# A change to a kernel

A Trainium2 kernel in raw Bass. Each change is traced through the code before it is run; then its result is given, and at the end why.

## The inputs

From the reference program:

~~~python
D_MODEL = 1024
BATCH = 1
SEQ = 1024
DEPTH = 1
DEC_BATCH = 8
DEC_SEQ = 16
PAST_LEN = 512
CHUNK = 64
Q_BLOCK = 128
EPS = 1e-6
D_FF = 2816
MLA_HEADS = 8
Q_LORA = 384
KV_LORA = 256
NOPE_DIM = 64
ROPE_DIM = 32
MLA_V_DIM = 64
ROPE_THETA = 10000.0
FOX_HEADS = 8
FOX_HEAD_DIM = 64
FOX_W = FOX_HEADS * FOX_HEAD_DIM
MIX_W = MLA_HEADS * MLA_V_DIM + FOX_W
IN_COLS = Q_LORA + KV_LORA + ROPE_DIM + 3 * FOX_W + FOX_HEADS
kernel_name = "mla_fox_macaron_streaming_step"
_drawn_inputs = setup_inputs
def setup_inputs(seed: int = 0) -> dict:
    key = jax.random.key(seed)
    ks = jax.random.split(key, 32)
    f32 = jnp.float32
    def nrm(k, shape, scale=1.0):
        return jax.random.normal(k, shape, f32) * scale
    def gain(k, n):
        return 1.0 + 0.02 * jax.random.normal(k, (DEPTH, n), f32)
    return {
        "x_prompt": nrm(ks[0], (BATCH, SEQ, D_MODEL)),
        "x_sample": nrm(ks[1], (DEC_BATCH, DEC_SEQ, D_MODEL)),
        "cache_mla_ckv": nrm(ks[2], (DEPTH, DEC_BATCH, PAST_LEN, KV_LORA)),
        "cache_mla_krope": nrm(ks[3], (DEPTH, DEC_BATCH, PAST_LEN, ROPE_DIM)),
        "cache_fox_k": nrm(ks[4], (DEPTH, DEC_BATCH, PAST_LEN, FOX_HEADS, FOX_HEAD_DIM)),
        "cache_fox_v": nrm(ks[5], (DEPTH, DEC_BATCH, PAST_LEN, FOX_HEADS, FOX_HEAD_DIM)),
        "cache_fox_logf": jax.nn.log_sigmoid(3.0 + nrm(ks[6], (DEPTH, DEC_BATCH, PAST_LEN, FOX_HEADS))),
        "g_ffn1_pre": gain(ks[7], D_MODEL),
        "g_ffn1_post": gain(ks[8], D_MODEL),
        "w_ffn1_gu": nrm(ks[9], (DEPTH, D_MODEL, 2 * D_FF), D_MODEL ** -0.5),
        "w_ffn1_down": nrm(ks[10], (DEPTH, D_FF, D_MODEL), D_FF ** -0.5),
        "g_mix_pre": gain(ks[11], D_MODEL),
        "g_mix_post": gain(ks[12], D_MODEL),
        "w_in": nrm(ks[13], (DEPTH, D_MODEL, IN_COLS), D_MODEL ** -0.5),
        "b_forget": 3.0 + 0.1 * nrm(ks[14], (DEPTH, FOX_HEADS)),
        "g_q_latent": gain(ks[15], Q_LORA),
        "w_q_up": nrm(ks[16], (DEPTH, Q_LORA, MLA_HEADS * (NOPE_DIM + ROPE_DIM)), Q_LORA ** -0.5),
        "g_kv_latent": gain(ks[17], KV_LORA),
        "w_kv_up": nrm(ks[18], (DEPTH, KV_LORA, MLA_HEADS * (NOPE_DIM + MLA_V_DIM)), KV_LORA ** -0.5),
        "w_out": nrm(ks[19], (DEPTH, MIX_W, D_MODEL), MIX_W ** -0.5),
        "g_ffn2_pre": gain(ks[20], D_MODEL),
        "g_ffn2_post": gain(ks[21], D_MODEL),
        "w_ffn2_gu": nrm(ks[22], (DEPTH, D_MODEL, 2 * D_FF), D_MODEL ** -0.5),
        "w_ffn2_down": nrm(ks[23], (DEPTH, D_FF, D_MODEL), D_FF ** -0.5),
    }
def setup_inputs(seed=0):
    import zlib
    import numpy as np
    out = dict(_drawn_inputs(seed))
    spreads = {}
    factors = {'g_ffn1_pre': 3.283,
     'g_ffn1_post': 4.945,
     'g_mix_post': 11.92,
     'g_q_latent': 8.0,
     'g_kv_latent': 3.02,
     'g_ffn2_pre': 21.505,
     'g_ffn2_post': 34.792,
     'cache_fox_logf': 4.089}
    for name, (base, spread) in spreads.items():
        noise = np.random.default_rng([zlib.crc32(name.encode()), seed]).standard_normal(out[name].shape)
        drawn = base * np.exp(spread * noise) if base else spread * noise
        out[name] = __import__('jax').numpy.asarray(drawn.astype(out[name].dtype))
    for name, factor in factors.items():
        out[name] = (out[name] * factor).astype(out[name].dtype)
    return out
~~~

## The kernel

This version passes the check below. Parts that the changes do not touch are left out, as marked.

~~~python
import numpy as np
import concourse.bass as bass
from concourse import mybir
from contextlib import ExitStack
F32, F32R, BF16 = mybir.dt.float32, mybir.dt.float32r, mybir.dt.bfloat16
ACT, ALU, AX = mybir.ActivationFunctionType, mybir.AluOpType, mybir.AxisListType
P = 128
D = 1024
KD = D // P
SEQ, DECB, DECT, PAST = 1024, 8, 16, 512
T = SEQ + DECB * DECT
TT = T // P
PT = SEQ // P
# ... lines 14 to 30 left out
    def sb(self, name, shape, dt=F32):
        return self.ctx.enter_context(self.nc.sbuf_tensor(f"{self.tag}_{name}", shape, dt))
    def ps(self, name, shape, dt=F32):
        return self.ctx.enter_context(self.nc.psum_tensor(f"{self.tag}_{name}", shape, dt))
    def sem(self, name):
        self.sems.append(self.ctx.enter_context(self.nc.semaphore(f"{self.tag}_{name}")))
        return self.sems[-1]
# ... lines 38 to 47 left out
        self.nc, self.tag, self.at, self.end = nc, tag, start, start + size
# ... lines 49 to 54 left out
class Boundary:
    def __init__(self, k, name, acc, acc_ready, ident, post, pre, buffers, flips, turned, groups=(TT,), order=tuple(range(TT))):
        self.acc, self.acc_ready, self.ident, self.turned = acc, acc_ready, ident, turned
        self.post, self.pre, self.flips = post, pre, flips
# ... lines 59 to 61 left out
        self.at = []
# ... lines 63 to 72 left out
        self.by_dve = 0 if pre is not None else 2
        self.summed, self.stored, self.flipped, self.hi_ok, self.lo_ok = [k.sem(f"{name}_{n}") for n in ("summed", "stored", "flipped", "hi_ok", "lo_ok")]
# ... lines 75 to 88 left out
    def load_and_store(self, sp, end=TT, start=0):
# ... lines 90 to 121 left out
    def act(self, act, s):
        self.act_norm(act, s)
        if self.pre is not None and self.tile(s, self.lag + 1) is not None:
# ... lines 125 to 133 left out
    def dve_norm(self, dve, s, low=None):
# ... lines 135 to 143 left out
        for m, t in self.stages(s):
# ... lines 145 to 149 left out
            dst = self.normed_rows[t % 2] if m else self.row(t)
# ... lines 151 to 173 left out
QL, KVL, ROPE, NOPE, VD = 384, 256, 32, 64, 64
H = 8
FW = H * 64
# ... lines 177 to 180 left out
QC, KC = QL // P, KVL // P
# ... lines 182 to 184 left out
        at = 0
# ... lines 186 to 201 left out
        self.both = [(cq, QL, gq_bc[:, :]), (ckv, KVL, gkv_bc[:, :])]
# ... lines 203 to 205 left out
class InputProjection:
# ... lines 207 to 209 left out
    R = 3
# ... lines 211 to 213 left out
        self.xT_hi, self.xT_lo, self.fox_rows, self.cq, self.ckv, self.gate = xT_hi, xT_lo, fox_rows, cq, ckv, gate
        self.w_at = [first_in] + [[k.sem(f"in_w_at{n}{h}") for h in range(2)] for n in range(1, self.NG)]
        self.hi_ok, self.lo_ok, self.piece_used, self.tile_ok, self.taken = [k.sem(f"in_{n}") for n in ("hi_ok", "lo_ok", "piece_used", "tile_ok", "taken")]
# ... lines 217 to 219 left out
    def load_latent(self, sp, m):
# ... lines 221 to 225 left out
        raw, hi, lo, source = self.latent.weights[m]
        sp.dma_start(raw, source).then_inc(self.raw_in, 16)
    def latent_high(self, act, m):
        raw, hi, lo, source = self.latent.weights[m]
        act.wait_ge(self.raw_in, 16 * (len(self.latent.consts) + m + 1))
        act.activation(hi, raw, ACT.Copy).then_inc(self.wide_hi, 1)
    def latent_low(self, dve, m):
        raw, hi, lo, source = self.latent.weights[m]
# ... lines 234 to 236 left out
        t, at = self.order[j], self.latent
        act.wait_ge(self.taken, (self.NG - 1) * TT + j + 1)
        for m, (rows, w, gain) in enumerate(at.both):
# ... lines 240 to 245 left out
        t, at = self.order[j], self.latent
        dve.wait_ge(self.squared, 2 * j + 2)
        for m, (rows, w, gain) in enumerate(at.both):
# ... lines 249 to 254 left out
        for m, (rows, w, gain) in enumerate(at.both):
# ... lines 256 to 368 left out
def feed_forward(nc, tag, ident, acc, acc_at, xT_hi, xT_lo, folded, a_rows, s_rows, t_rows, w_gu, w_down, gu_raw, gu_in, rows_of, entry_pre, exit_post, exit_pre, load_next, follow):
    with Tools(nc, tag) as k:
# ... lines 371 to 393 left out
        bank = k.ps("bank", [P, 8, HALF])
# ... lines 395 to 400 left out
        dn_hi_ok, a_hi_ok, dn_lo_ok, a_lo_ok, eaten, down_ready, taken = [
# ... lines 402 to 421 left out
        if rows_of:
            near = region("near", FFN_AT + KD * 2 * P * 4, KD * 2 * P * 4)
            rows = [near.take("row3", [P, D])[:, :]]
            entry_gain = near.take("entry_gain", [P, D])[:, :]
            last = region("last", slot_at + 7 * 4096 + 6912 + 2304 + 4608, 3 * D * 4)
            rows = [last.take(f"row{n}", [P, D])[:, :] for n in range(3)] + rows
# ... lines 428 to 431 left out
            entry_gain_in, squared, mean_ok, root_ok, rstd_ok, normed, flipped, turned_ok = [
# ... lines 433 to 453 left out
        after = follow(k, lambda j: bank[:, (3, 0, 4)[j % 3], :]) if follow is not None else None
        with k.block() as block:
            @block.sync
            def _(sp):
# ... lines 458 to 460 left out
                def store(at):
                    sp.wait_ge(prod_ok, at.count(4, 4))
                    src = a_st[at.b][:, :].rearrange("p (h n) -> p h n", h=2)
                    dst = a_rows[bass.ds(at.count(P, 0), P), :]
# ... lines 465 to 477 left out
                def down(n):
# ... lines 479 to 488 left out
                    rows = i * P
# ... lines 490 to 723 left out
            def _(dve):
# ... lines 725 to 760 left out
                def product(at, c, half):
                    col = half * TH + c * CW[0]
                    if c == 0 and half == 1 and not (isinstance(at.i, int) and at.count(1, 0) < 2):
                        dve.wait_ge(s_stored, at.like(64, 0))
                    if half:
                        dve.wait_ge(up2_ok, at.count(2, c + 1))
                        dve.wait_ge(silu2_ok, at.count(2, c + 1))
                    else:
                        dve.wait_ge(read[P_24], at.count(2, c + 1))
                        dve.wait_ge(silu1_ok, at.count(2, c + 1))
                    up, gate = (u4, gate2) if half else (u2, gate1)
                    dve.tensor_tensor(a_st[at.b][:, col:col + CW[c]], up[c][:, :], gate[c][:, :], ALU.mult).then_inc(prod_ok, 1)
# ... lines 773 to 949 left out
            def _(pe):
                def product(at, n, c, ready):
                    ready(n, c)
                    for kk in range(KH):
                        last = split_product(pe, place_of(n, c), w_hi[n][:, kk, :], w_lo[n][:, kk, :],
                                             folded.moving(folded.hi[n], c, kk), folded.moving(folded.lo[n], c, kk), kk == 0, kk == KH - 1)
                    last.then_inc(made[n], 1)
                def weights_ready(at):
                    def ready(n, c):
# ... lines 959 to 1062 left out
def latents(nc, tag, ident, cq, ckv, gate, latent, b_forget, cos_sin, q_rows, kv_rows, region, krope, logf, ckv_out, krope_out, logf_out):
    R = 3
    HQ = H * QW // 2
    with Tools(nc, tag) as k:
# ... lines 1067 to 1074 left out
        flip = k.ps("flip", [P, 4, HALF])
        prod = k.ps("prod", [P, 4, HALF])
        consts_in, flipped, hi_ok, lo_ok, made, taken, rotated, roped = [
# ... lines 1078 to 1081 left out
        both = ((cq, QL, cqT_hi, cqT_lo, QC), (ckv, KVL, ckvT_hi, ckvT_lo, KC))
# ... lines 1083 to 1193 left out
KROWS = NM + PT
# ... lines 1195 to 1208 left out
def prompt_attention(nc, tag, ident, ident_bf, mask_bf, spin_cols, kdim, scale, loaded, load_count, stage_head, stage_ops, v_of, o_rows, o_at, load_next, stacked=False):
    with Tools(nc, tag) as k:
# ... lines 1211 to 1232 left out
        staged = k.sem("staged")
# ... lines 1234 to 1240 left out
        s_ready = k.sem("s_ready")
# ... lines 1242 to 1255 left out
        with k.block() as block:
# ... lines 1257 to 1322 left out
            def _(dve):
                def preparation(n, b, step):
                    for r in PREP_AT.get(step, ()):
                        _, hi, lo = prep_parts(b, r)
                        dve.wait_ge(prep_hi, n * PREP + (r + 1))
                        rows = 64 if stacked else kdim
# ... lines 1329 to 1356 left out
                def clear(b):
                    if stacked:
                        return clear_stacked(b)
                    for x in (qT_hi, qT_lo, kT_lo, kT_hi):
                        rows = slice(kdim // 32 * 32, KROWS)
# ... lines 1362 to 1469 left out
def mla_prompt(nc, ident, ident_bf, mask_bf, spin_cols, q_rows, kv_rows, krope, o_rows, load_next):
    def stage(pool, n, q_st, k_st, done):
        pool.tensor_copy(q_st[:, :, :], q_rows[:, 0:PT, bass.ds(n * QW, QW)]).then_inc(done, 1)
        pool.tensor_copy(k_st[:, :, 0:NOPE], kv_rows[:, :, bass.ds(n * (NOPE + VD), NOPE)]).then_inc(done, 1)
# ... lines 1474 to 1477 left out
def load_fox_rows(sp, fox_rows, rows, loaded):
    for n in range(3):
        sp.dma_start(rows[n][:, :, :], fox_rows[n, 0:SEQ, :].rearrange("(t p) n -> p t n", p=P)).then_inc(loaded, 16)
def fox_prompt(nc, ident, ident_bf, mask_bf, spin_cols, tri, ones, logf, rows, loaded, o_rows, load_next):
    scale = 64 ** -0.5
    with Tools(nc, "decay") as k:
        q_decay = k.sb("q_decay", [P, PT, H, 2])
        k_decay = k.sb("k_decay", [P, PT, H, 2])
        with Tools(nc, "cumsum") as c:
            within = c.ps("within", [P, PT, H])
            totals = c.ps("totals", [P, PT, H])
            cum = c.sb("cum", [P, PT, H])
            cum_hi = c.sb("cum_hi", [P, PT, H], F32R)
            cum_lo = c.sb("cum_lo", [P, PT, H])
            before = c.sb("before", [P, PT, H])
            summed, step = c.sem("summed"), c.sem("step")
            with k.block() as block:
# ... lines 1495 to 1500 left out
                def _(dve):
# ... lines 1502 to 1507 left out
                    dve.tensor_tensor(cum[:, :, :], within[:, :, :], before[:, :, :], ALU.add).then_inc(step, 1)
                    dve.wait_ge(step, PT + 1)
                    dve.tensor_copy(cum_hi[:, :, :], cum[:, :, :]).then_inc(step, 1)
                    dve.wait_ge(step, PT + 2)
                    dve.tensor_tensor(cum_lo[:, :, :], cum[:, :, :], plain(cum_hi[:, :, :]), ALU.subtract).then_inc(step, 1)
# ... lines 1513 to 1516 left out
        def stage(pool, n, q_st, k_st, done):
            pool.tensor_copy(q_st[:, :, 0:64], rows[0][:, :, bass.ds(n * 64, 64)]).then_inc(done, 1)
            pool.tensor_copy(q_st[:, :, 72:74].unsqueeze(2), q_decay[:, :, bass.ds(n, 1), :]).then_inc(done, 1)
            pool.memset(q_st[:, :, 74:76], 1 / scale).then_inc(done, 1)
            pool.tensor_copy(k_st[:, :, 0:64], rows[1][:, :, bass.ds(n * 64, 64)]).then_inc(done, 1)
            pool.memset(k_st[:, :, 72:74], 1.0).then_inc(done, 1)
            pool.tensor_copy(k_st[:, :, 74:76].unsqueeze(2), k_decay[:, :, bass.ds(n, 1), :]).then_inc(done, 1)
# ... lines 1524 to 1526 left out
NEW = DECT
CK = PAST // P
KEYS = PAST + NEW
PAIR = 2 * NEW
BH = DECB * H
assert BH == 64 and H * NEW == P and PAST % 64 == 0 and NEW <= 64
def load_setup_rows(sp, cache_logf, fox_rows, ckv_out, krope_out, w_kv_up, logf_out, s, rows_in):
    tail = slice(SEQ, T)
    for dst, src in ((s["logs_in"][:, :, :, :], cache_logf.rearrange("b (p r) h -> p b r h", r=CK)), (s["fq"][:, :], fox_rows[0, tail, :]),
# ... lines 1536 to 1538 left out
        sp.dma_start(dst, src).then_inc(rows_in, 16)
def load_keys(sp, at, kr, fk, cache_krope, cache_fk, loaded):
    for dst, src in ((kr, cache_krope), (fk, cache_fk)):
        sp.dma_start(dst[:, :, :], cache_rows(src, at)).then_inc(loaded, 16)
def cache_rows(src, at):
    return src[at, :, :].rearrange("b (p r) n -> p (b r) n", r=CK)
def sample_setup(nc, ident, q_sample, select, rows_in, load_first_keys, s):
    with Tools(nc, "setup") as k:
        logs_r = k.sb("logs_r", [P, CK, DECB, H])
        logs = k.sb("logs", [BH, KEYS])
        ones = k.sb("ones", [BH, KEYS])
        cum = k.sb("cum", [BH, KEYS])
        logs_in, new_logs, fq, fk, cn, kn = [s[n] for n in ("logs_in", "new_logs", "fq", "fk", "cn", "kn")]
        qnT = k.sb("qnT", [NOPE, H, P])
        wkT = k.sb("wkT", [NOPE, H, KVL])
        flip = k.ps("flip", [P, 4, HALF])
        regrouped, sel_at, flipped, moved, ready, scanned = [k.sem(n) for n in ("regrouped", "sel_at", "flipped", "moved", "ready", "scanned")]
        sel_low, sel_high = s["aug_l"][0:BH, :, :], s["aug_l"][BH:P, :, :]
        with k.block() as block:
            @block.sync
            def _(sp):
                sp.dma_start(sel_low, select).then_inc(sel_at, 16)
                sp.dma_start(sel_high, select).then_inc(sel_at, 16)
                load_first_keys(sp)
                sp.wait_ge(sel_at, 32)
            @block.gpsimd
            def _(pool):
                pool.memset(s["qbd"][:, :, :, :], 0.0).then_inc(ready, 1)
                pool.memset(ones[:, :], 1.0).then_inc(ready, 1)
            @block.tensor
            def _(pe):
                pe.wait_ge(rows_in, 112)
                pe.wait_ge(regrouped, 1)
                for r in range(CK):
                    last = pe.transpose(flip[0:BH, 0, r * P:r * P + P], logs_r[:, r, :, :].rearrange("p b h -> p (b h)"), ident[:, :])
                last.then_inc(flipped, 1)
                for n, rows in ((1, fq), (2, fk)):
                    for c in range(4):
                        last = pe.transpose(flip[:, n, c * P:c * P + P], rows[:, c * P:c * P + P], ident[:, :])
                    last.then_inc(flipped, 1)
# ... lines 1579 to 1581 left out
                pe.transpose(flip[0:BH, 3, KVL + P:KVL + P + NEW], new_logs[:, :, :].rearrange("t b h -> t (b h)"), ident[0:NEW, 0:NEW]).then_inc(flipped, 1)
                heads = q_sample[:, :].rearrange("p (h n) -> p h n", n=QW)
                for n in range(4, 8):
                    pe.wait_ge(moved, n - 3)
# ... lines 1586 to 1591 left out
                    last.then_inc(flipped, 1)
                for n in range(8, 12):
                    pe.wait_ge(moved, n - 3)
# ... lines 1595 to 1597 left out
                    last.then_inc(flipped, 1)
                for n in range(12, 16):
                    pe.wait_ge(moved, 12 if n == 12 else n - 3)
# ... lines 1601 to 1604 left out
                    last.then_inc(flipped, 1)
            @block.vector
            def _(dve):
                dve.wait_ge(rows_in, 112)
                dve.tensor_copy(logs_r[:, :, :, :].rearrange("p r b h -> p b r h"), logs_in[:, :, :, :]).then_inc(regrouped, 1)
                dve.wait_ge(flipped, 1)
                dve.tensor_copy(logs[:, 0:PAST].rearrange("q (p r) -> q r p", r=CK), flip[0:BH, 0, :].rearrange("q (r p) -> q r p", r=CK)).then_inc(moved, 1)
                dve.wait_ge(flipped, 2)
                dve.wait_ge(ready, 1)
                for j in range(2):
                    for c in range(4):
                        src = flip[64 * j:64 * j + 64, 1, c * P:c * P + P].rearrange("p (b t) -> p b t", t=NEW)
                        last = dve.tensor_scalar(s["qbd"][64 * j:64 * j + 64, c, :, j * NEW:(j + 1) * NEW], src, 64 ** -0.5, None, ALU.mult)
                last.then_inc(moved, 1)
                dve.wait_ge(flipped, 3)
                dve.tensor_copy(s["knT"][:, :, :], flip[:, 2, :].rearrange("p (c n) -> p c n", c=4)).then_inc(moved, 1)
                dve.wait_ge(flipped, 4)
                dve.tensor_copy(s["cnT"][:, :, :], flip[:, 3, 0:KVL].rearrange("p (c n) -> p c n", c=KC))
                dve.tensor_copy(s["krnT"][:, :], flip[0:ROPE, 3, KVL:KVL + P])
                dve.tensor_copy(logs[:, PAST:KEYS], flip[0:BH, 3, KVL + P:KVL + P + NEW]).then_inc(moved, 1)
                for n in range(4, 8):
                    dve.wait_ge(flipped, n + 1)
                    hs = slice(n % 2 * 4, n % 2 * 4 + 4)
                    if n < 6:
                        dve.tensor_copy(qnT[:, hs, :], flip[0:NOPE, n % 4, :].rearrange("p (h n) -> p h n", h=4)).then_inc(moved, 1)
                    else:
                        dve.tensor_copy(s["qrT"][:, :, hs, :].rearrange("p b h t -> p h b t"), flip[0:ROPE, n % 4, :].rearrange("p (h b t) -> p h b t", h=4, t=NEW)).then_inc(moved, 1)
                for n in range(8, 12):
                    dve.wait_ge(flipped, n + 1)
                    dve.tensor_copy(wkT[:, (n - 8) * 2:(n - 8) * 2 + 2, :], flip[0:NOPE, n % 4, :].rearrange("p (h n) -> p h n", h=2)).then_inc(moved, 1)
                for n in range(12, 16):
                    dve.wait_ge(flipped, n + 1)
                    c, hs = (n - 12) // 2, slice(n % 2 * 4, n % 2 * 4 + 4)
                    dve.tensor_copy(s["qcT"][:, c, :, hs, :].rearrange("p b h t -> p h b t"), flip[:, n % 4, :].rearrange("p (h b t) -> p h b t", h=4, t=NEW)).then_inc(moved, 1)
                dve.wait_ge(ready, 2)
# ... lines 1640 to 1646 stand in the diff
                dve.wait_ge(sel_at, 32)
                grid = sel_high.rearrange("q b (h t) -> q (b h) t", t=NEW)
                dve.tensor_tensor(grid, grid, s["l_new"][BH:P, :].unsqueeze(1).broadcast_to([BH, BH, NEW]), ALU.mult)
def sample_attention(nc, ident, ident_bf, mask_bf, pair_pick, s, cache_ckv, cache_krope, cache_fk, cache_fv, fox_rows, ckv_out, o_rows, prompt_rows, prompt_loaded, keys_in):
    with Tools(nc, "dec") as k:
        ckv_in, kr, fk = [[s[f"{n}{b}"] for b in range(2)] for n in ("ckv_in", "kr", "fk")]
        ckv = [k.sb(f"ckv{b}", [P, CK, KVL]) for b in range(2)]
        fv = [s["fv0"], s["fv1"]]
# ... lines 1655 to 1664 stand in the diff
        p_sb = [k.sb(f"p_sb{m}", [P, KEYS]) for m in range(2)]
        pT = [k.sb(f"pT{m}", [P, CK, P]) for m in range(2)]
        pTn = [k.sb(f"pTn{m}", [NEW, P]) for m in range(2)]
        nmax, total, inverse = [k.sb(n, [P, 2, 2]) for n in ("nmax", "total", "inverse")]
        head_scale = k.sb("head_scale", [P, 2, 2])
        folded = k.sb("folded", [P, 64])
        o_mla = k.sb("o_mla", [P, DECB, KVL])
        o_fox = k.sb("o_fox", [P, DECB, 64])
        flip = k.ps("flip", [P, 2, HALF])
        scores = k.ps("scores", [P, 3 * HALF])
        mla_at, fox_at = 0, 3 * HALF - KEYS
        pT_ps = k.ps("pT_ps", [P, 2, HALF])
        o_ps = k.ps("o_ps", [P, HALF])
        out_bank = [pT_ps[:, 0, :], o_ps[:, :]]
        span = [scores[:, mla_at:mla_at + KEYS], scores[:, fox_at:fox_at + KEYS]]
        cached_part = [span[0][:, 0:PAST], span[1][:, NEW:KEYS]]
        new_part = [span[0][:, PAST:KEYS], span[1][:, 0:NEW]]
        p_cached = [p_sb[0][:, 0:PAST], p_sb[1][:, NEW:KEYS]]
        p_new = [p_sb[0][:, PAST:KEYS], p_sb[1][:, 0:NEW]]
        pTn_ps = [scores[0:NEW, HALF + (m + 1) * P:HALF + (m + 2) * P] for m in range(2)]
        values_in = [k.sem(f"values_in{b}") for b in range(2)]
# ... lines 1686 to 1704 stand in the diff
                def values(i, b):
                    sp.wait_ge(pv_ok, i * 4 + (2 * b + 2))
                    sp.dma_start(fv[b][:, :, :], cache_rows(cache_fv, bass.ds(i * 2 + b, 1))).then_inc(values_in[b], 16)
                    new = bass.ds(i * (2 * NEW) + (b * NEW + SEQ), NEW)
                    sp.dma_start(cn[b][:, :], ckv_out[new, :]).then_inc(values_in[b], 16)
                    sp.dma_start(vn[b][:, :], fox_rows[2, new, :]).then_inc(values_in[b], 16)
                with sp.Fori(0, DECB // 2 - 1) as i:
                    for b in range(2):
                        values(i, b)
                        sp.wait_ge(flip_ready, i * (2 * FLIPS) + (2 * FLIPS + (b + 1) * FLIPS))
                        load_keys(sp, bass.ds(i * 2 + (b + 2), 1), kr[b], fk[b], cache_krope, cache_fk, keys_in[b])
                        sp.wait_ge(kept, i * 2 + (b + 3))
                        sp.dma_start(ckv_in[b][:, :, :], cache_rows(cache_ckv, bass.ds(i * 2 + (b + 2), 1))).then_inc(keys_in[b], 16)
                for b in range(2):
# ... lines 1719 to 1739 stand in the diff
                    return act.activation(dst, src, ACT.Copy)
                def keep(i2, b):
                    act.wait_ge(keys_in[b], i2 * (16 * LOADS) + 16 * LOADS)
                    act.wait_ge(pv_ok, i2 * 4 + (2 * b + 2))
                    copy(ckv[b][:, :, :], ckv_in[b][:, :, :]).then_inc(kept, 1)
                def exponents(i2, b):
                    act.wait_ge(max_ok, i2 * 4 + (2 * b + 2))
                    for m in range(2):
                        act.activation(p_sb[m][:, :], span[m], ACT.Exp, bias=nmax[:, b, m:m + 1],
                                       scale=QW ** -0.5 if m == 0 else 1.0, accum_out=total[:, b, m:m + 1]).then_inc(exp_ok, 1)
                def stream(i, b, follows):
# ... lines 1751 to 1766 stand in the diff
                    for b in range(2):
                        stream(i, b, True)
                for b in range(2):
                    stream(DECB // 2 - 1, b, b == 0)
            @block.vector
            def _(dve):
                def maxima(i2, b):
                    for m in range(2):
                        dve.wait_ge(s_ready, i2 * 4 + (4 + 2 * b + m + 1))
                        dve.tensor_reduce(nmax[:, b, m:m + 1], span[m], axis=AX.X, op=ALU.max, negate=True).then_inc(max_ok if m else raw_max, 1)
                        if m == 0:
                            dve.wait_ge(raw_max, i2 * 2 + (b + 1))
                            dve.tensor_scalar(nmax[:, b, 0:1], nmax[:, b, 0:1], QW ** -0.5, None, ALU.mult).then_inc(max_ok, 1)
                def outputs(i, b):
                    n, n2 = i * 2 + b, i * 4 + 2 * b
                    dve.wait_ge(exp_ok, n2 + 2)
                    dve.reciprocal(inverse[:, b, :], total[:, b, :]).then_inc(inverse_ok, 1)
                    dve.wait_ge(inverse_ok, n + 1)
                    dve.wait_ge(pv_ok, n2 + (4 + 1))
                    dve.tensor_scalar(o_mla[:, bass.ds(n, 1), :], out_bank[0][:, 0:KVL].unsqueeze(1), inverse[:, b, 0:1], None, ALU.mult).then_inc(mla_taken, 1)
                    dve.tensor_scalar(head_scale[:, b, :], pair_pick, inverse[:, b, 1:2], None, ALU.mult).then_inc(scaled_ok, 1)
                    dve.wait_ge(scaled_ok, n + 1)
                    dve.wait_ge(pv_ok, n2 + (4 + 2))
                    dve.tensor_scalar(folded[:, :], o_ps[:, 0:64], head_scale[:, b, 0:1], None, ALU.mult).then_inc(half_ok, 1)
# ... lines 1791 to 1801 stand in the diff
                        stream(i, b, True)
                for b in range(2):
                    stream(DECB // 2 - 1, b, b == 0)
            @block.tensor
            def _(pe):
                pe.sem_inc(flip_ready, 2 * FLIPS)
                pe.sem_inc(kept, 2)
                pe.sem_inc(s_ready, 4)
# ... lines 1810 to 1823 stand in the diff
                        last = pe.matmul(out, w, x, start=(c == 0), stop=(c == len(pairs) - 1 and not more))
                    return last
# ... lines 1826 to 1849 stand in the diff
                    pe.wait_ge(mla_taken, n + 1)
                    for m in range(2):
                        pe.wait_ge(exp_ok, n2 + (m + 1))
                        for r in range(CK):
                            last = pe.transpose(pT_ps[:, m, r * P:r * P + P], p_cached[m][:, r * P:r * P + P], ident[:, :])
                        if m == 0:
                            last.then_inc(pt_ready, 1)
                    for m in range(2):
# ... lines 1858 to 1868 stand in the diff
                    pe.wait_ge(fox_taken, n + 1)
                    for r in range(CK):
                        for c in range(4):
                            rows = slice(c * PAIR, c * PAIR + PAIR)
                            pe.matmul(o_ps[rows, 0:P], pT[1][:, r, rows], fv[b][:, r, c * P:c * P + P], start=(r == 0), stop=False)
                    for c in range(4):
                        rows = slice(c * PAIR, c * PAIR + PAIR)
                        last = pe.matmul(o_ps[rows, 0:P], pTn[1][:, rows], vn[b][:, c * P:c * P + P], start=False, stop=True)
# ... lines 1877 to 1884 left out
        with Tools(nc, "back") as e:
# ... lines 1886 to 1891 left out
            with e.block() as block:
# ... lines 1893 to 1915 left out
                def _(dve):
                    for n, (b, m) in enumerate(units):
                        dve.wait_ge(hop, n + 1)
                        if m == 0:
                            dve.tensor_copy(olT[:, :, :, b, :], banks[n % 4][:, 0:KVL].rearrange("p (c h t) -> p c h t", c=KC, t=NEW)).then_inc(hopped, 1)
# ... lines 1921 to 1928 left out
def output_projection(nc, tag, ident, w_out, raw, raw_at, w_at, ring_at, folded, acc, post, pre, load_next):
    with Tools(nc, tag) as k:
# ... lines 1931 to 1937 left out
        flip = k.ps("flip", [P, 2, HALF])
        leave_flip = k.ps("leave_flip", [P, 4, HALF])
        w_lo = [k.sem(f"w_lo_{n}") for n in ("pool", "dve")]
        w_hi, flipped, hi_ok, lo_ok, made, taken = [k.sem(n) for n in ("w_hi", "flipped", "hi_ok", "lo_ok", "made", "taken")]
# ... lines 1942 to 2035 left out
def layer(nc, x_prompt, x_sample, cache_ckv, cache_krope, cache_fk, cache_fv, cache_logf, g1_pre, g1_post, w1_gu, w1_down,
# ... lines 2037 to 2040 left out
    a_rows = [nc.dram_tensor(f"a_rows{n}", [FF, T], F32, kind="Internal").ap() for n in range(2)]
# ... lines 2042 to 2046 left out
    with Tools(nc, "all") as k:
        ident = k.sb("ident", [P, P])
# ... lines 2049 to 2090 left out
        with Tools(nc, "mix") as m:
            fox_loaded = m.sem("fox_loaded")
            logf, krope = m.sb("logf", [P, TT, H]), m.sb("krope", [P, TT, ROPE])
            with Tools(nc, "lat") as l:
# ... lines 2095 to 2100 left out
                ckv, gate = top.take("ckv", [P, TT, KVL + ROPE]), top.take("gate", [P, TT, H])
# ... lines 2102 to 2107 left out
                kv_rows, q_rows = up.take("kv_rows", [P, PT, D]), up.take("q_rows", [P, TT, H * QW])
                latents(nc, "latents", ident, cq, ckv, gate, latent, b_forget, cos_sin, q_rows, kv_rows, up,
                        krope, logf, ckv_out, krope_out, logf_out)
            own = {}
            places = (
                (Region(nc, "dec_tail", xT_at + KD * T * 8 - KC * D * 4, KC * D * 4), dict(w_kv=[P, KC, D])),
                (Region(nc, "dec_past", xT_at + (PT * D + TT * H * QW) * 4, KD * T * 8 - (PT * D + TT * H * QW + KC * D) * 4),
                 dict(logs_in=[P, DECB, CK, H], new_logs=[NEW, DECB, H], cn=[P, KVL], kn=[P, ROPE], fq=[P, FW])),
                (Region(nc, "dec_high", nc.sbuf_usable_end // 32 * 32 - 2 * CK * (KVL + ROPE + FW) * 4 - FW * 4, 2 * CK * (KVL + ROPE + FW) * 4 + FW * 4),
                 dict(fk=[P, FW], **{f"{n}{b}": [P, CK, w] for b in range(2) for n, w in (("ckv_in", KVL), ("kr", ROPE), ("fk", FW))})),
                (Region(nc, "dec_x", xT_at, (PT * D + TT * H * QW) * 4), dict(
                    qbd=[P, 4, DECB, 2 * NEW], qcT=[P, KC, DECB, H, NEW], aug_l=[P, DECB, P], knT=[P, 4, P], cnT=[P, KC, P], krnT=[ROPE, P],
                    qrT=[ROPE, DECB, H, NEW], aug_r=[P, KEYS], l_new=[P, NEW], fv0=[P, CK, FW], fv1=[P, CK, FW])))
            for region, parts in places:
                own |= {name: region.take(name, shape) for name, shape in parts.items()}
            setup_in = m.sem("setup_in")
            keys_in = [m.sem(f"keys_in{b}") for b in range(2)]
            def load_first_keys(sp):
                for b in range(2):
                    load_keys(sp, bass.ds(b, 1), own[f"kr{b}"], own[f"fk{b}"], cache_krope, cache_fk, keys_in[b])
                    sp.dma_start(own[f"ckv_in{b}"][:, :, :], cache_rows(cache_ckv, bass.ds(b, 1))).then_inc(keys_in[b], 16)
            mla_prompt(nc, ident, ident_bf, mask_bf[:, 0:P], mask_bf[:, 0:2 * P], q_rows, kv_rows, krope, acc,
                       lambda sp: load_setup_rows(sp, cache_logf, fox_rows, ckv_out, krope_out, w_kv_up, logf_out, own, setup_in))
            with Tools(nc, "dec_all") as d:
# ... lines 2132 to 2145 left out
def kernel(**inputs):
# ... lines 2147 to 2179 left out
    y, ckv, krope, fox, logf = (r[f"out_{n}"] for n in outs)
    results = [y[:SEQ].reshape(1, SEQ, D), y[SEQ:].reshape(DECB, DECT, D)]
    for rows, lead in ((slice(0, SEQ), (1, 1, SEQ)), (slice(SEQ, T), (1, DECB, DECT))):
# ... lines 2183 to 2185 left out
~~~

## The check

Each version is built for the chip and then run in the instruction-level simulator with its race detector on. The run must end, and the outputs must be finite and agree with the reference within bounds. A version can fail by a data race, a semaphore race, a deadlock, NaN or inf, wrong values, a read of memory that it has not written, or a refusal by the build. The simulator fills memory that was never written with NaN and refuses most reads of bytes that still belong to an earlier tile.

## Change 1, to the kernel above

~~~diff
--- before.py
+++ after.py
@@ -1640,7 +1640,8 @@
                 dve.wait_ge(moved, 16)
                 dve.tensor_tensor_scan(cum[:, :], ones[:, :], logs[:, :], 0.0, ALU.mult, ALU.add).then_inc(scanned, 1)
                 dve.wait_ge(scanned, 1)
-                dve.tensor_scalar(s["aug_r"][0:BH, :], cum[:, :], -1.0, None, ALU.mult)
+                dve.tensor_scalar(s["aug_r"][0:BH, 0:PAST].rearrange("q (r p) -> q r p", r=CK), cum[:, 0:PAST].rearrange("q (p r) -> q r p", r=CK), -1.0, None, ALU.mult)
+                dve.tensor_scalar(s["aug_r"][0:BH, PAST:KEYS], cum[:, PAST:KEYS], -1.0, None, ALU.mult)
                 dve.memset(s["aug_r"][BH:P, :], 1.0)
                 dve.tensor_copy(s["l_new"][BH:P, :], cum[:, PAST:KEYS]).then_inc(scanned, 1)
                 dve.wait_ge(scanned, 2)
@@ -1655,10 +1656,10 @@
         cn = [k.sb(f"cn{b}", [NEW, KVL]) for b in range(2)]
         vn = [k.sb(f"vn{b}", [NEW, FW]) for b in range(2)]
         ckvT = k.sb("ckvT", [P, KC, PAST])
-        krT = k.sb("krT", [ROPE, PAST])
+        krT = k.sb("krT", [P, P])
         fkT = k.sb("fkT", [P, 4, PAST])
         qc = [k.sb(f"qc{b}", [P, KC, P]) for b in range(2)]
-        qr = [k.sb(f"qr{b}", [ROPE, P]) for b in range(2)]
+        qr = k.sb("qr", [P, 2, CK, P])
         qf = [k.sb(f"qf{b}", [P, 4, 2 * NEW]) for b in range(2)]
         qa = [k.sb(f"qa{b}", [P, P]) for b in range(2)]
         kf_new = [k.sb(f"kf_new{b}", [P, 4, NEW]) for b in range(2)]
@@ -1686,19 +1687,17 @@
         staged = k.sem("staged")
         kept = k.sem("kept")
         flip_ready = k.sem("flip_ready")
-        flip_ok = [k.sem("flip_ok_act"), k.sem("flip_ok_dve")]
+        by_act, by_dve = k.sem("flips_by_act"), k.sem("flips_by_dve")
+        zeroed, new_ok = k.sem("zeroed"), k.sem("new_ok")
         s_ready = k.sem("s_ready")
         raw_max, max_ok, exp_ok, pt_ready, pt_ok = [k.sem(n) for n in ("raw_max", "max_ok", "exp_ok", "pt_ready", "pt_ok")]
         pv_ok = k.sem("pv_ok")
         inverse_ok, scaled_ok, half_ok, mla_taken, fox_taken = [k.sem(n) for n in ("inverse_ok", "scaled_ok", "half_ok", "mla_taken", "fox_taken")]
-        LOADS, STAGES, FLIPS = 3, 5, 7
-        flips = [([P, c, "ckv"], ckvT[:, c, :]) for c in range(KC)] + [([ROPE, 0, "kr"], krT[:, :])] + [([P, c, "fk"], fkT[:, c, :]) for c in range(4)]
-        def flip_rows(b, g, r):
-            (_, c, what), _ = flips[g]
-            source = {"ckv": ckv_in, "kr": kr, "fk": fk}[what][b]
-            return source[:, r, :] if what == "kr" else source[:, r, c * P:c * P + P]
-        def flip_number(b, g):
-            return b * FLIPS + g
+        LOADS, STAGES, FLIPS = 3, 4 + CK, 7
+        bank = [flip[:, 0, :], flip[:, 1, :], pT_ps[:, 1, :]]
+        flips = [("ckv", c, ckvT[:, c, :]) for c in range(KC)] + [("kr", 0, krT[:, :])] + [("fk", c, fkT[:, c, :]) for c in range(4)]
+        flip_at = [0, 1, 2, 0, 1, 2, 0]
+        act_flips, dve_flips = (1, 4, 6), (0, 2, 3, 5)
         with k.block() as block:
             @block.sync
             def _(sp):
@@ -1719,21 +1718,24 @@
                     values(DECB // 2 - 1, b)
             @block.gpsimd
             def _(pool):
+                pool.memset(qr[:, :, :, :], 0.0).then_inc(zeroed, 1)
+                pool.wait_ge(zeroed, 1)
                 with pool.Fori(0, DECB // 2) as i:
                     for b in range(2):
                         n = i * 2 + b
                         pool.wait_ge(s_ready, i * 4 + (2 * b + 2))
                         pool.tensor_copy(qc[b][:, :, :].unsqueeze(2), s["qcT"][:, :, bass.ds(n, 1), :, :].rearrange("p c b h t -> p c b (h t)")).then_inc(staged, 1)
-                        pool.tensor_copy(qr[b][:, :].unsqueeze(1), s["qrT"][:, bass.ds(n, 1), :, :].rearrange("p b h t -> p b (h t)")).then_inc(staged, 1)
                         pool.tensor_copy(qf[b][:, :, :].unsqueeze(2), s["qbd"][:, :, bass.ds(n, 1), :]).then_inc(staged, 1)
                         pool.tensor_copy(qa[b][:, :].unsqueeze(1), s["aug_l"][:, bass.ds(n, 1), :]).then_inc(staged, 1)
                         pool.tensor_copy(kf_new[b][:, :, :], s["knT"][:, :, bass.ds(n * NEW, NEW)]).then_inc(staged, 1)
-            def take_flips(eng, copy, parity, i2, b):
-                for g, ((parts, _, _), dst) in enumerate(flips):
-                    G = flip_number(b, g)
-                    if G % 2 == parity:
-                        eng.wait_ge(flip_ready, i2 * (2 * FLIPS) + (2 * FLIPS + G + 1))
-                        copy(dst, flip[0:parts, parity, :]).then_inc(flip_ok[parity], 1)
+                        pool.wait_ge(staged, n * STAGES + 4)
+                        for r in range(CK):
+                            pool.tensor_copy(qr[r * ROPE:r * ROPE + ROPE, b, r, :].unsqueeze(1), s["qrT"][:, bass.ds(n, 1), :, :].rearrange("p b h t -> p b (h t)")).then_inc(staged, 1)
+                        pool.wait_ge(staged, n * STAGES + STAGES)
+            def take_flip(eng, copy, g, i2, b, taken):
+                what, _, dst = flips[g]
+                eng.wait_ge(flip_ready, i2 * (2 * FLIPS) + ((2 + b) * FLIPS + g + 1))
+                copy(dst, bank[flip_at[g]][:, 0:P] if what == "kr" else bank[flip_at[g]]).then_inc(taken, 1)
             @block.scalar
             def _(act):
                 def copy(dst, src):
@@ -1751,16 +1753,16 @@
                     def cached(m):
                         return copy(pT[m][:, :, :], pT_ps[:, m, :].rearrange("p (r n) -> p r n", r=CK))
                     act.wait_ge(pt_ready, i * 4 + (2 * b + 1))
-                    cached(0)
+                    cached(0).then_inc(pt_ok, 1)
                     act.wait_ge(pt_ready, i * 4 + (2 * b + 2))
-                    copy(pTn[0][:, :], pTn_ps[0])
-                    copy(pTn[1][:, :], pTn_ps[1]).then_inc(pt_ok, 1)
                     cached(1).then_inc(pt_ok, 1)
                     if follows:
-                        take_flips(act, copy, 0, i + b, 1 - b)
+                        for g in act_flips:
+                            take_flip(act, copy, g, i + b, 1 - b, by_act)
                         keep(i + b, 1 - b)
                         exponents(i + b, 1 - b)
-                take_flips(act, copy, 0, 0, 0)
+                for g in act_flips:
+                    take_flip(act, copy, g, 0, 0, by_act)
                 keep(0, 0)
                 exponents(0, 0)
                 with act.Fori(0, DECB // 2 - 1) as i:
@@ -1791,11 +1793,16 @@
                     dve.wait_ge(half_ok, n + 1)
                     dve.scalar_tensor_tensor(o_fox[:, bass.ds(n, 1), :], o_ps[:, 64:P].unsqueeze(1), head_scale[:, b, 1:2], folded[:, :].unsqueeze(1), ALU.mult, ALU.add).then_inc(fox_taken, 1)
                 def stream(i, b, follows):
+                    dve.wait_ge(pt_ready, i * 4 + (2 * b + 2))
+                    for m in range(2):
+                        dve.tensor_copy(pTn[m][:, :], pTn_ps[m]).then_inc(new_ok, 1)
                     if follows:
-                        take_flips(dve, dve.tensor_copy, 1, i + b, 1 - b)
+                        for g in dve_flips:
+                            take_flip(dve, dve.tensor_copy, g, i + b, 1 - b, by_dve)
                         maxima(i + b, 1 - b)
                     outputs(i, b)
-                take_flips(dve, dve.tensor_copy, 1, 0, 0)
+                for g in dve_flips:
+                    take_flip(dve, dve.tensor_copy, g, 0, 0, by_dve)
                 maxima(0, 0)
                 with dve.Fori(0, DECB // 2 - 1) as i:
                     for b in range(2):
@@ -1810,14 +1817,26 @@
                 pe.sem_inc(pv_ok, 4)
                 for free in (mla_taken, fox_taken):
                     pe.sem_inc(free, 1)
-                def transpose_keys(i2, b):
+                def taken(i2, b, act_count, dve_count):
+                    pe.wait_ge(by_act, i2 * (2 * len(act_flips)) + (b * len(act_flips) + act_count))
+                    pe.wait_ge(by_dve, i2 * (2 * len(dve_flips)) + (b * len(dve_flips) + dve_count))
+                def transpose_keys(i2, b, last_stream=None):
                     pe.wait_ge(keys_in[b], i2 * (16 * LOADS) + 16 * LOADS)
-                    for g, ((parts, _, _), _) in enumerate(flips):
-                        G = flip_number(b, g)
-                        if not isinstance(i2, int) or G // 2 or i2:
-                            pe.wait_ge(flip_ok[G % 2], i2 * FLIPS + G // 2)
-                        for r in range(CK):
-                            last = pe.transpose(flip[0:parts, G % 2, r * P:r * P + P], flip_rows(b, g, r), ident[:, :])
+                    act_at, dve_at = i2 * (2 * len(act_flips)) + b * len(act_flips), i2 * (2 * len(dve_flips)) + b * len(dve_flips)
+                    for g, (what, c, _) in enumerate(flips):
+                        to = bank[flip_at[g]]
+                        if g == 2 and last_stream is not None:
+                            pe.wait_ge(pt_ok, last_stream + 2)
+                        if g == 4:
+                            pe.wait_ge(by_act, act_at + 1)
+                        if g in (3, 5, 6):
+                            pe.wait_ge(by_dve, dve_at + {3: 1, 5: 2, 6: 3}[g])
+                        if what == "kr":
+                            last = pe.transpose(to[:, 0:P], kr[b][:, :, :].rearrange("p r n -> p (r n)"), ident[:, :])
+                        else:
+                            rows = {"ckv": ckv_in, "fk": fk}[what][b]
+                            for r in range(CK):
+                                last = pe.transpose(to[:, r * P:r * P + P], rows[:, r, c * P:c * P + P], ident[:, :])
                         last.then_inc(flip_ready, 1)
                 def product(out, pairs, more):
                     for c, (w, x) in enumerate(pairs):
@@ -1826,24 +1845,23 @@
                 def score(i2, b, last_stream=None):
                     n = i2 * 2 + b
                     new = bass.ds(n * NEW, NEW)
-                    def copied(groups):
-                        for e in range(2):
-                            pe.wait_ge(flip_ok[e], i2 * FLIPS + (flip_number(b, groups) + 1 - e) // 2)
                     def head_pairs(out, keys):
                         for c in range(4):
                             pe.matmul(out[c * PAIR:c * PAIR + PAIR, :], qf[b][:, c, :], keys(c), start=True, stop=False)
                     pe.wait_ge(staged, n * STAGES + STAGES)
-                    copied(KC + 1)
-                    product(cached_part[0], [(qc[b][:, c, :], ckvT[:, c, :]) for c in range(KC)] + [(qr[b][:, :], krT[:, :])], False)
+                    taken(i2, b, 1, 2)
+                    product(cached_part[0], [(qc[b][:, c, :], ckvT[:, c, :]) for c in range(KC)], True)
+                    for r in range(CK):
+                        pe.matmul(cached_part[0][:, r * P:r * P + P], qr[:, b, r, :], krT[:, :], start=False, stop=(r == CK - 1))
                     if last_stream is not None:
-                        pe.wait_ge(pt_ok, last_stream + 1)
+                        pe.wait_ge(new_ok, last_stream + 2)
                     head_pairs(new_part[1], lambda c: kf_new[b][:, c, :])
                     pe.matmul(new_part[1], qa[b][:, :], s["aug_r"][:, PAST:KEYS], start=False, stop=False)
                     pe.matmul(new_part[1], ident_bf[:, :], mask_bf, start=False, stop=True)
-                    product(new_part[0], [(qc[b][:, c, :], s["cnT"][:, c, new]) for c in range(KC)] + [(qr[b][:, :], s["krnT"][:, new])], False).then_inc(s_ready, 1)
-                    copied(FLIPS)
+                    product(new_part[0], [(qc[b][:, c, :], s["cnT"][:, c, new]) for c in range(KC)] + [(qr[0:ROPE, b, 0, :], s["krnT"][:, new])], False).then_inc(s_ready, 1)
+                    taken(i2, b, len(act_flips), len(dve_flips))
                     head_pairs(cached_part[1], lambda c: fkT[:, c, :])
-                    pe.matmul(cached_part[1], qa[b][:, :], s["aug_r"][:, 0:PAST].rearrange("q (p r) -> q r p", r=CK), start=False, stop=True).then_inc(s_ready, 1)
+                    pe.matmul(cached_part[1], qa[b][:, :], s["aug_r"][:, 0:PAST], start=False, stop=True).then_inc(s_ready, 1)
                 def stream(i, b, follows):
                     n2 = i * 4 + 2 * b
                     n = i * 2 + b
@@ -1858,11 +1876,12 @@
                         last = pe.transpose(pTn_ps[m], p_new[m], ident[:, :])
                     last.then_inc(pt_ready, 1)
                     if follows:
-                        transpose_keys(i + b, 1 - b)
+                        transpose_keys(i + b, 1 - b, n2)
                         score(i + b, 1 - b, n2)
                     pe.wait_ge(values_in[b], i * (16 * LOADS) + 16 * LOADS)
                     pe.wait_ge(kept, i * 2 + (b + 3))
                     pe.wait_ge(pt_ok, n2 + 2)
+                    pe.wait_ge(new_ok, n2 + 2)
                     for r in range(CK):
                         pe.matmul(out_bank[0][:, 0:KVL], pT[0][:, r, :], ckv[b][:, r, :], start=(r == 0), stop=False)
                     pe.matmul(out_bank[0][:, 0:KVL], pTn[0][:, :], cn[b][:, :], start=False, stop=True).then_inc(pv_ok, 1)
~~~

### Trace

1. Hunks in order.
- Setup: `aug_r[0:BH]` is written in two parts, with the cached columns in (r p) order.
- `krT` becomes [128,128] and `qr` becomes one [128,2,4,128] tile.
- New semaphores `by_act`, `by_dve`, `zeroed`, `new_ok`; `STAGES` = 8; `pT_ps[:,1,:]` joins the two `flip` banks as `bank[2]`.
- Pool: memset of `qr`, four copies to partitions 32r, two waits on `staged`; `take_flip` replaces `take_flips`.
- ACT: loses the `pTn` copies, `cached(0)` increments `pt_ok`, and it takes flips 1, 4, 6.
- DVE: gains the `pTn` copies and takes flips 0, 2, 3, 5.
- PE `transpose_keys`: new waits and one transpose for `kr`.
- PE `score`: four rope matmuls, a wait on `new_ok`, plain `aug_r`.
- PE `stream`: passes `n2` and waits on `new_ok`.

2. `aug_r` order. `cum` column p·4+r goes to column r·128+p, which is the column the old reader's "q (p r) -> q r p" produced and where `fkT` holds key (p, r). Columns 512:528 are written separately, so rows 0:64 are fully covered. The two writes are disjoint, and both follow `wait_ge(scanned, 1)`. The block exit that orders them before `sample_attention` is left out.

3. Rope values. `kr[b]` is [128, 4, 32]; flattened and transposed it gives `krT[32r+n, p]` = key (p, r), element n. `qr[:, b, r, :]` holds the query in rows 32r..32r+31 and zeros elsewhere, so matmul r contracts over 128 rows and keeps only block r, into columns 128r..128r+127. Do these `start=False` matmuls add or overwrite? The Trainium skill's "PSUM — Partial Sum Buffer" states that a matmul without the first flag adds where the written bit is set. `product(..., True)` has just written all 512 columns of bank 0 on 128 partitions, and no `start=True` touches that bank in between, so they add. The new-key term uses `qr[0:ROPE, b, 0, :]` and `krnT`, both on partitions 0 to 31.

4. `qr` written before read? The memset covers the tile, and `pool.wait_ge(zeroed, 1)` precedes every copy. Stream n adds 4 + 4 = 8 to `staged`; PE waits for `n * STAGES + STAGES` = 8, 16, ..., 64 for n = 7. Pool's own waits are 4 and 8, then 12 and 16, each equal to the number issued so far. Overwriting `qr[:, b]` needs `s_ready >= 2n+2` with a preset of 4: n = 0 and 1 pass at once, n = 2 needs 6, the end of score 0, which was the last reader of slot 0, and n = 7 needs 16, the end of score 5. Pool also stops at 8n+8 before the next stream, so later increments cannot fill PE's count early.

5. Legality of the Pool copy. Source is partitions 0 to 31, destination starts at 0, 32, 64 or 96, both in SBUF and fp32. The Trainium skill's "GPSIMD Engine Reference" says each core works on its own 16 partitions for ordinary compute, and its reach table gives cores 0 and 1 access to all four quadrants. On a copy whose output starts in another quadrant the Trainium skill does not say. No printed line shows a refusal, so this stays an open risk and not a finding. The four copies write disjoint partitions and read only `qrT`, written in setup.

6. Flip bank reuse, with `flip_at = [0,1,2,0,1,2,0]`. Within a stream `by_dve` counts g = 0, 2, 3, 5 as 1 to 4, and `by_act` counts g = 1, 4, 6 as 1 to 3.
- g=3 (bank 0) waits for `dve_at+1`, the copy of g=0.
- g=4 (bank 1) waits for `act_at+1`, the copy of g=1.
- g=5 (bank 2) waits for `dve_at+2`, the copy of g=2.
- g=6 (bank 0) waits for `dve_at+3`, the copy of g=3.
For stream 1 the bases are 3 and 4; for stream 7 (i2=3, b=1) they are 21 and 28. g=0 and g=1 carry no wait, but the previous `score` ran `taken(i2, b, 3, 4)`, so all seven earlier copies had finished. `take_flip` waits for 14 + 7n + g + 1, which is 15 at the start and 70 at the end, matching the preset of 14 plus 56 increments.

7. `bank[2]` is also `pT_ps[:,1,:]`. Can g=2 overwrite probabilities that ACT is still reading? `pe.wait_ge(pt_ok, last_stream + 2)` needs 2n+2. ACT adds one for `cached(0)` and one for `cached(1)` per stream, and the next stream's `cached(0)` needs a `pt_ready` not yet issued, so both copies are done. In the other direction, the next stream's transposes into `pT_ps[:,1]` come after `taken(..., 3, 4)`, which includes DVE's read of g=5. Stream 0 has no earlier user in this block; its PE prologue is left out.

8. `pTn` on DVE. `pTn_ps` lies in columns 640:896 of `scores`, bank 1. DVE waits for `pt_ready >= 2n+2`, attached to the last transpose; the Trainium skill's "TensorE: Matmul & The Clock Gate" states that matmuls finish in program order, so both transposes and the previous stream's reads of `pTn` are complete. ACT's Exp reads of bank 1 ended earlier through `exp_ok`. PE's next bank 1 writes, `new_part[1]` at 1008:1024 and `new_part[0]` at 512:528, wait for `new_ok >= last_stream + 2`. The writes to `cached_part[0]` before that wait are in bank 0. The value matmuls wait for `new_ok >= n2 + 2`, which is 16 for the last stream and also frees `pTn_ps` for the next transposes.

9. Key tiles. `taken(i2, b, 1, 2)` covers g=1 on ACT and g=0, 2 on DVE, that is both `ckvT` halves and `krT`. The second `taken` covers `fkT` (g=3 to 6). Overwrites of these tiles wait on `flip_ready` increments from transposes that follow the previous score's matmuls on PE. The reload of `kr[b]` waits for `flip_ready >= 14 + 7(n+1)`, still seven per stream.

10. Cycle check for stream n. PE's g=2 needs `pt_ok`, and ACT's `cached` calls need only `pt_ready`, already issued. DVE's `pTn` copies need the same and come before its flips. Each PE wait in step 6 names a copy of an earlier flip. `keep(n+1)` needs `pv_ok >= 2n+4`, the values of stream n−1, done before. DVE's `outputs(n)` follows `maxima(n+1)`, and PE issues score n+1 before the values of n without needing `mla_taken` beyond n+1, which `outputs(n−1)` supplied. Every wait points backwards.

11. Space. `qr` grows from 1024 to 4096 bytes and `krT` shrinks from 2048 to 512, a net 1536 bytes per partition; the total cannot be formed from the printed lines. PSUM stays at 2+3+2+1 = 8 banks. Semaphores grow by two.

12. No fault follows from the printed lines. The riskiest new shared access is g=2 writing `pT_ps[:,1,:]`, closed by `pe.wait_ge(pt_ok, last_stream + 2)` and, on the return, by the second `taken`. What remains possible is a build refusal of the partition-shifted Pool copy or of the extra 1536 bytes. The forecast is that the version passes.

Verdict before the run: it passes the check (chance of passing: 74 in 100).

### Result

The version passed the check. It also gave the right result on a Trainium2 chip.

## Why change 1 passed

A near version failed with a data race:

~~~text
RaceCondition: Serialization hazard (Pool instruction with Q7 core 2 reading SBUF partitions 32-47 then Pool instruction with Q7 core 0 reading SBUF partitions 32-47): the earlier instruction is Pool instruction #296 and engine Pool is only synchronized with Pool instructions through #295 when the current instruction issues; two Q7 cores both reading, or both writing, the same 16 SBUF partitions at the same time can corrupt data and hang the Pool engine (seen on trn2 hardware). Make the Pool engine wait for the earlier instruction's completion before it issues the current one.
Earlier instruction:
[cut]
~~~

From that version to this one (the hunks that bear on the fault; 4 others are left out):

~~~diff
--- before.py
+++ after.py
@@ -1730,10 +1726,11 @@
                         pool.wait_ge(s_ready, i * 4 + (2 * b + 2))
                         pool.tensor_copy(qc[b][:, :, :].unsqueeze(2), s["qcT"][:, :, bass.ds(n, 1), :, :].rearrange("p c b h t -> p c b (h t)")).then_inc(staged, 1)
-                        for r in range(CK):
-                            rows = slice(r * ROPE, r * ROPE + ROPE)
-                            pool.tensor_copy(qr[rows, b, r, :].unsqueeze(1), s["qrT"][rows, bass.ds(n, 1), :, :].rearrange("p b h t -> p b (h t)")).then_inc(staged, 1)
                         pool.tensor_copy(qf[b][:, :, :].unsqueeze(2), s["qbd"][:, :, bass.ds(n, 1), :]).then_inc(staged, 1)
                         pool.tensor_copy(qa[b][:, :].unsqueeze(1), s["aug_l"][:, bass.ds(n, 1), :]).then_inc(staged, 1)
                         pool.tensor_copy(kf_new[b][:, :, :], s["knT"][:, :, bass.ds(n * NEW, NEW)]).then_inc(staged, 1)
+                        pool.wait_ge(staged, n * STAGES + 4)
+                        for r in range(CK):
+                            pool.tensor_copy(qr[r * ROPE:r * ROPE + ROPE, b, r, :].unsqueeze(1), s["qrT"][:, bass.ds(n, 1), :, :].rearrange("p b h t -> p b (h t)")).then_inc(staged, 1)
+                        pool.wait_ge(staged, n * STAGES + STAGES)
             def take_flip(eng, copy, g, i2, b, taken):
                 what, _, dst = flips[g]
~~~

The weakest place is the new loop of four 32-partition `pool.tensor_copy` calls into `qr`, which stands beside the 128-partition copies `qc`, `qf`, `qa` and `kf_new` on the same queue. The near version ran its `qr` copies between `qc[b]` and `qf[b]` with no wait, each reading `s["qrT"][rows, ...]` at partitions 32r to 32r+31. The message has core 2 and then core 0 reading partitions 32-47. The later instruction is the r = 1 copy, the only one that starts at partition 32, so that core 0 reads 32-47. The earlier one is a 128-partition copy, where core 2 reads them; the message's text is cut, but `qc[b]`, issued just before the loop, fits.

The rule comes from the message: two Q7 cores must not both read, or both write, the same 16 partitions without a completion wait between the instructions. The Trainium skill's "GPSIMD Engine Reference" says consecutive Pool instructions are no barrier between cores. On trn2 this has been seen to corrupt data and hang the engine, as the message says; the near version was not run on a chip.

Here `pool.wait_ge(staged, n * STAGES + 4)` (4, 12, ..., 60) finishes the wide copies first, and `pool.wait_ge(staged, n * STAGES + STAGES)` (8, 16, ..., 64) finishes the narrow ones before the next stream. Between these waits the copies all read partitions 0 to 31 and write disjoint quadrants. The source moved too, from `s["qrT"][rows, ...]` to `s["qrT"][:, ...]`: by the message's core numbering that alone ends the reported pair of reads, since cores 0 and 1 then read 0-31 in wide and narrow copies alike. The waits are still what separates the writes, where core 2 of a wide copy and core 0 of the r = 1 copy both reach partitions 32-47. Removing only the waits: not run.

The trace in hindsight. Step 5 takes each core to have its own fixed 16 partitions, which is false: in a Pool compute instruction the cores are counted from the operand's start partition. Steps 6 to 8 closed the PSUM reuse of `pT_ps[:, 1, :]` and `pTn_ps` with correct counts. Step 4 counted Pool's waits (4, 8, 12, 16) but credited them only with keeping PE's count exact; neither it nor step 5 saw that they keep different Q7 cores off the same 16 partitions. Step 12 therefore ranked the PSUM bank as riskiest and missed this hazard. The result settles step 5's doubt (the partition-shifted copy builds, and the chip's result was right) and step 11's 1536 bytes. Step 2 rested on the left-out block exit, and steps 7 and 10 on PE's left-out prologue.

To carry over. Disjoint tensors do not close this check.
